# A change to a kernel

A Trainium2 kernel in raw Bass. Each change is traced through the code before it is run; then its result is given, and at the end why.

## The inputs

From the reference program:

~~~python
D_MODEL = 2048
BATCH = 1
SEQ = 256
DEPTH = 2
CHUNK = 64
N_MIXERS = 2
N_A = (DEPTH + N_MIXERS - 1) // N_MIXERS
N_B = DEPTH // N_MIXERS
NORM_EPS = 1e-6
SGU_BLOCK = 128
SGU_WIDTH = 2 * D_MODEL
SGU_GROUPS = 16
SGU_GROUP_DIM = SGU_WIDTH // SGU_GROUPS
MLA_HEADS = 16
Q_LORA_RANK = 448
KV_LORA_RANK = 512
QK_NOPE_DIM = 128
QK_ROPE_DIM = 64
V_HEAD_DIM = 128
MLA_WIDTH = MLA_HEADS * V_HEAD_DIM
ROPE_THETA = 10000.0
Q_BLOCK = 128
DEPTH_2 = 1
HG_HEADS = 8
HG_KDIM = 128
HG_VDIM = 128
HG_QF = HG_HEADS * HG_KDIM
HG_WIDTH = HG_HEADS * HG_VDIM
HG_CHUNK = 64
AT_HEADS = 16
AT_KV_HEADS = 2
AT_HEAD_DIM = 64
AT_GROUP = AT_HEADS // AT_KV_HEADS
AT_WIDTH = AT_HEADS * AT_HEAD_DIM
AT_KV_WIDTH = AT_KV_HEADS * AT_HEAD_DIM
WINDOW = 128
BLOCK = 128
D_FF = 4 * D_MODEL
EPS = 1e-6
SPLIT_SIZES = (HG_QF, HG_QF, HG_WIDTH, HG_WIDTH, AT_WIDTH, AT_KV_WIDTH, AT_KV_WIDTH, D_MODEL, D_MODEL)
D_IN = sum(SPLIT_SIZES)
_drawn_inputs = setup_inputs
def setup_inputs(seed=0):
    out = dict(first_inputs(seed))
    for name, value in second_inputs(seed + 1).items():
        if name != "x":
            out[name + "_2"] = value
    return out
def setup_inputs(seed=0):
    import zlib
    import numpy as np
    out = dict(_drawn_inputs(seed))
    spreads = {}
    factors = {'ada_b': 2.765,
     'sgu_norm_g': 5.411,
     'sgu_b_s': 4.506,
     'mla_q_norm_g': 7.779,
     'mla_kv_norm_g': 3.465,
     'q_norm_2': 3.831,
     'k_norm_2': 5.216,
     'sinks_2': 27.317}
    for name, (base, spread) in spreads.items():
        noise = np.random.default_rng([zlib.crc32(name.encode()), seed]).standard_normal(out[name].shape)
        drawn = base * np.exp(spread * noise) if base else spread * noise
        out[name] = __import__('jax').numpy.asarray(drawn.astype(out[name].dtype))
    for name, factor in factors.items():
        out[name] = (out[name] * factor).astype(out[name].dtype)
    return out
~~~

## The kernel

This version passes the check below. Parts that the changes do not touch are left out, as marked.

~~~python
from contextlib import ExitStack, contextmanager
import concourse.bass as bass
import numpy as np
from concourse import mybir
ALU = mybir.AluOpType
ACT = mybir.ActivationFunctionType
F32 = mybir.dt.float32
F32R = mybir.dt.float32r
BF16 = mybir.dt.bfloat16
U32 = mybir.dt.uint32
AX = mybir.AxisListType.X
P = 128
T = 2
S = 256
D = 2048
KT = D // P
W2 = 4096
NB = 512
EPS = 1e-6
RAWS = 4
CHUNKS = 4
CW = 1024
AHEAD = 3
LAND = 80
# ... lines 25 to 27 left out
C_ID, C_TRI, C_ROPE, C_MASK, C_DIST, C_SLOPE, C_END = 0, 128, 256, 512, 896, 1280, 1296
A_C, A_PRE, A_POST, A_MIX, A_FFN, A_KVG, A_ROWS = 0, 16, 48, 80, 96, 112, 116
B_ADA, B_BS, B_QG, B_ROWS = 0, 96, 112, 116
def constants():
# ... lines 32 to 50 left out
    def __init__(self, base=0):
        self.base, self.each, self.turn = base, 0, None
    def at(self, more=0):
        v = self.base + more
        return v if self.turn is None else self.turn * self.each + v
# ... lines 56 to 58 left out
        self.raw, self.chunk, self.acc, self.stg, self.tg, self.ada, self.nrm, self.dv, self.ac, self.po, self.head, self.swa, self.hg, self.sq, self.kept, self.bsq, self.sums = self.by.values()
@contextmanager
def turns(eng, n, n_turns, **each):
# ... lines 62 to 64 left out
            c.each, c.turn = each.get(k, 0), i
        yield i
    wrong = {k: c.base - start[k] for k, c in n.by.items() if c.base - start[k] != c.each and not (k == "raw" and c.base == start[k])}
# ... lines 68 to 75 stand in the diff
STAGED = PARTIAL + 2 * 59
BEFORE_FFN = STAGED - 8 * 8
LAST_BANKS = 0
SPATIAL = (0, 4, 1, 5, 2, 6, 3, 7)
HEADS = 16
HEADS_C = 2 * HEADS_W
# ... lines 82 to 95 left out
PIECES = ((0, 0), (0, 1), (1, 0), (1, 1), (0, 2), (1, 2), (0, 3), (1, 3))
PAIRS = tuple((t, p) for t in range(2) for p in range(4)) + tuple((t, p) for p in range(4, 8) for t in range(2))
TILE_PAIRS = tuple((t, p) for t in range(2) for p in range(8))
def turned_place(k):
# ... lines 100 to 105 stand in the diff
    return ADA_HEAD + PHASES * PHASE_A + g + (min(g, MIXED) - FIRST) // 2 + min(max(g - HEADS_W, 0), 32) // 2 + (g == MIXED - 1)
def build(nc, d, out):
    ctx = ExitStack()
    with ctx:
        def sb(name, shape, dt=F32):
            return ctx.enter_context(nc.sbuf_tensor(name, shape, dt))
        def sem(name):
            return ctx.enter_context(nc.semaphore(name))
        cst = sb("cst", [P, C_END])
        va, vb = sb("va", [P, A_ROWS]), sb("vb", [P, B_ROWS])
        mod = sb("mod", [P, 2, 48])
        cond = sb("cond", [P, KT])
        hscale = sb("hscale", [P, KT])
        gpost = sb("gpost", [P, KT])
        ones = sb("ones", [P, 1])
        rows = sb("rows", [P, 272])
        ss, var, sd, rstd = (sb(k, [P, T]) for k in ("ss", "var", "sd", "rstd"))
        bss = sb("bss", [P, T, 4])
        xss = sb("xss", [P, T, 4])
        early = sb("early", [P, 1])
        cnt = sb("cnt", [P, T, 8, 6])
        agg, nmr = sb("agg", [P, 2 * T]), sb("nmr", [P, T])
        tick = sb("tick", [P, RAWS + 1])
        a_hi = ctx.enter_context(nc.sbuf_tensor("a_hi", [P, KT, S], F32R, align_bytes=2 * CW))
        a_lo = ctx.enter_context(nc.sbuf_tensor("a_lo", [P, KT, S], F32R, align_bytes=2 * CW))
# ... lines 131 to 135 left out
        raw = sb("raw", [P, RAWS, 2 * CW])
        stage = sb("stage", [P, T, NB])
        tf = sb("tf", [P, 2, NB])
        acc, acc_s, acc_b = sb("acc", [P, NB]), sb("acc_s", [P, NB]), sb("acc_b", [P, NB])
        with nc.sbuf_tensor("ws", [P, 16, P], F32) as ws, nc.sbuf_tensor("wt", [P, 16, P], F32) as wt, \
                nc.sbuf_tensor("gain", [P, W2], F32) as gain:
            xt = gain[:, :].rearrange("p (k s) -> p k s", k=KT)
        with ExitStack() as over:
            def ov(name, shape):
                return over.enter_context(nc.sbuf_tensor(name, shape, F32))
# ... lines 146 to 158 left out
            nrm = ov("nrm", [P, 3, T, 18])
# ... lines 160 to 172 left out
        junk = stage[:, :, :].rearrange("p t n -> p (t n)").bitcast(BF16)
# ... lines 174 to 179 left out
        ident = cst[:, C_ID:C_ID + P]
        tri = cst[:, C_TRI:C_TRI + P]
        ps = ctx.enter_context(nc.psum_tensor("ps", [P, 8, NB], F32))
# ... lines 183 to 191 stand in the diff
        v_ready, ln_done, sp_turned, sp_kept, sp_mixed, vm_act, vm_vec = (sem(k) for k in ("v_ready", "ln_done", "sp_turned", "sp_kept", "sp_mixed", "vm_act", "vm_vec"))
        gain_cols, gate_rows, x_updated = sem("gain_cols"), sem("gate_rows"), sem("x_updated")
        dv_step, po_step = sem("dv_step"), sem("po_step")
        c_ready, kr_kept = sem("c_ready"), sem("kr_kept")
        m_qn_kept, m_kn_kept, m_v_kept, m_roped, m_scored, m_maxed, m_exped, m_turned, m_ptk, m_pv, m_rcp, m_out = (
            sem(k) for k in ("m_qn_kept", "m_kn_kept", "m_v_kept", "m_roped", "m_scored", "m_maxed", "m_exped", "m_turned", "m_ptk", "m_pv", "m_rcp", "m_out"))
        y_ready = sem("y_ready")
        q_cur, w_scored, w_maxed, w_exped, w_turned, w_ptk, w_pv, w_rcp, w_out = (
            sem(k) for k in ("q_cur", "w_scored", "w_maxed", "w_exped", "w_turned", "w_ptk", "w_pv", "w_rcp", "w_out"))
        h_in, h_fg, h_log, h_turned, h_cumk, h_diff, h_exp, h_prod, h_amm, h_am, h_ktk, h_upd, h_st, h_om, h_sq, h_v1, h_sd1, h_done = (
            sem(f"h_{k}") for k in ("in", "fg", "log", "turned", "cumk", "diff", "exp", "prod", "amm", "am", "ktk", "upd", "st", "om", "sq", "v1", "sd1", "done"))
        q_ss, q_sd, q_normed, q_turned, q_kept = (sem(k) for k in ("q_ss", "q_sd", "q_normed", "q_turned", "q_kept"))
        stored, ws_landed, ln_scaled = sem("stored"), sem("ws_landed"), sem("ln_scaled")
        vu_done = sem("vu_done")
        block_sq, gate_kept, y_gated = sem("block_sq"), sem("gate_kept"), sem("y_gated")
        half_done, x_done = sem("half_done"), sem("x_done")
        xt_kept, rounded, scales, centred = sem("xt_kept"), sem("rounded"), sem("scales"), sem("centred")
# ... lines 209 to 212 left out
        def kslab(w, r, col, width=NB, kts=4):
            return w.rearrange("(k p) n -> p k n", p=P)[:, kts * r:kts * (r + 1), bass.ds(col, width)]
        def load(sp, n, *parts):
            k = n.raw.base % RAWS
            sp.wait_ge(raw_free, n.raw.at(1))
            for place, source, adds in parts:
                sp.dma_start(place(raw[:, k, :]), source).then_inc(landed[k], adds)
            n.raw.base += 1
        def whole(kts=4, width=NB):
            return lambda s: s[:, 0:kts * width].rearrange("p (k n) -> p k n", k=kts)
        def sp_block(sp, n, w, col, k0=0, slabs=4, ada=None, half=0):
# ... lines 224 to 227 left out
        def sp_pairs(sp, n, w, col, n_turns, k0=0, slabs=4, ada=None):
            per = 8 * slabs // 4 + (4 if ada is not None else 0)
            with turns(sp, n, n_turns, raw=per) as i:
                for b in range(2):
                    a = None if ada is None else (ada[0], i * NB + ada[1])
                    sp_block(sp, n, w, i * (2 * NB) + (col + b * NB), k0, slabs, a, b)
# ... lines 234 to 244 stand in the diff
                (ra[A_FFN:A_FFN + 16], d["norm_ffn_2"].rearrange("a (r q) -> (a r) q", q=P)),
                (ra[A_KVG:A_KVG + 4], d["mla_kv_norm_g"].rearrange("a (r q) -> (a r) q", q=P)),
                (rb[B_ADA:B_ADA + 96], d["ada_b"].rearrange("a (r q) -> (a r) q", q=P)),
# ... lines 248 to 265 stand in the diff
                    sp_pairs(sp, n, m, col, 2, k0=k0, ada=(ada1, (2 * j - 2) * NB) if j else (ada0, 10 * NB))
            for b in range(4):
                for g in range(4):
# ... lines 269 to 283 left out
            def head_parts(kind, i, e):
# ... lines 285 to 289 left out
                if kind == "z":
                    k0, col = i % 8 * 2, 1024 + i // 8 * NB
                    return [(lambda s: s[:, e * CW:(e + 1) * CW].rearrange("p (k n) -> p k n", k=2), wk[:, k0:k0 + 2, col:col + NB])]
                col, k0 = i // 2 * 1024, i % 2 * 2
# ... lines 294 to 297 left out
            for r in range(len(chunks) // 2):
                parts = [p for e in range(2) for p in head_parts(*chunks[2 * r + e], e)]
# ... lines 300 to 334 left out
        def hi_next(act, n, ahead=AHEAD):
            q = n.chunk.base + ahead
            r = raw_of(q)
            here = LAND * (r // RAWS + 1)
            if n.raw.turn is not None:
                here = n.raw.turn * (LAND // RAWS * n.raw.each) + here
            act.wait_ge(landed[r % RAWS], here)
            act.wait_ge(chunk_used, n.chunk.at(ahead + 1))
            nc.scalar.activation(hi[:, q % CHUNKS, :], raw[:, r % RAWS, q % 2 * CW:(q % 2 + 1) * CW],
                                 ACT.Copy).then_inc(hi_ready, 1)
        def act_steps(act, n, k, last=False):
            for s in range(k):
                if not last or s < k - AHEAD:
                    hi_next(act, n)
                n.chunk.base += 1
# ... lines 350 to 385 left out
        def act_block_squares(act, n, src, b):
            act.wait_ge(stage_free, 2 + n.stg.base)
            for t in range(T):
                act.wait_ge(block_sq, n.bsq.at(1))
                nc.scalar.activation(block_junk[:, t * NB:(t + 1) * NB], src[:, t, b * NB:(b + 1) * NB], ACT.Square,
                                     accum_out=bss[:, t, b:b + 1]).then_inc(block_sq, 1)
                n.bsq.base += 1
        def act_pairs_squared(act, n, dst, src, raws=8):
            with turns(act, n, 2, raw=raws, chunk=16, acc=4, stg=0 if dst else 4, bsq=4) as i:
                for b in range(2):
# ... lines 396 to 398 left out
                    for t in range(T):
# ... lines 400 to 404 left out
                        nc.scalar.activation(block_junk[:, t * NB:(t + 1) * NB], src[:, t, cols], ACT.Square,
                                             accum_out=bss[:, t, bass.ds(i * 2 + b, 1)]).then_inc(block_sq, 1)
                        n.bsq.base += 1
        def act_block_squared(act, n, b):
            cols = slice(b * NB, (b + 1) * NB)
            act_result(act, n, lambda t: y[:, t, cols])
            for t in range(T):
                act.wait_ge(acc_free, n.acc.at(3 + t))
                act.wait_ge(block_sq, n.bsq.at(1))
                nc.scalar.activation(gated_junk[:, t * NB:(t + 1) * NB], y[:, t, cols], ACT.Square,
                                     accum_out=bss[:, t, b:b + 1]).then_inc(block_sq, 1)
                n.bsq.base += 1
        def act_squares(act, n, src, ready=None):
            for t in range(T):
                if ready is not None:
                    act.wait_ge(x_updated, ready + t + 1)
                one = src(t)
                if n.sq.base or t:
                    act.wait_ge(n_ss, n.sq.base + t)
                nc.scalar.activation(junk[:, 0:one.shape[-1]], one, ACT.Square, accum_out=ss[:, t:t + 1]).then_inc(n_ss, 1)
            n.sq.base += 2
# ... lines 426 to 431 left out
        def act_split(act, n, groups, dst, w=P, scale=None, modulated=False, fresh=False, bank=4):
            for g in range(groups):
                if modulated:
                    n.kept.base += 1
                    act.wait_ge(t_kept, n.kept.base)
                    source = tf[0:w, n.tg.base % 2, :]
                else:
                    act.wait_ge(t_turned, n.tg.base + 1)
                    source = ps[0:w, bank + n.tg.base % 2, :]
                if g == 0 and not fresh:
                    act.wait_ge(chunk_used, n.chunk.base + CHUNKS)
                if scale is None:
                    ins = nc.scalar.activation(dst[0:w, 2 * g:2 * g + 2, :], source.rearrange("p (k s) -> p k s", k=2), ACT.Copy)
                else:
                    for e in range(2):
                        ins = nc.scalar.activation(dst[0:w, 2 * g + e, :], source[:, e * S:(e + 1) * S], ACT.Copy, scale=scale(2 * g + e))
                ins.then_inc(t_hi, 1)
                n.tg.base += 1
# ... lines 450 to 464 left out
        def act_pair(act, n, i, t, p, layer, rounds_only=False):
            act.wait_ge(t_turned, n.tg.base + 1)
            to = slice(t * P, (t + 1) * P)
            for e in range(0 if rounds_only else 2):
# ... lines 469 to 471 left out
                else:
                    if i >= 4 and e == 0:
                        act.wait_ge(t_lo, n.tg.base - 3)
                    ins = nc.scalar.activation(turned_x[:, i % 4, e, :], bank, ACT.Identity,
                                               bias=mod[:, layer, k:k + 1], scale=hscale[:, k:k + 1])
            if layer is not None:
                if not rounds_only:
                    ins.then_inc(t_kept, 1)
                n.kept.base += 1
                act.wait_ge(t_kept, n.kept.base)
                ins = nc.scalar.activation(a_hi[:, 2 * p:2 * p + 2, to], turned_x[:, i % 4, :, :], ACT.Copy)
            ins.then_inc(t_hi, 1)
            n.tg.base += 1
# ... lines 485 to 507 stand in the diff
                                                   bias=mod[:, 0, k:k + 1], scale=hscale[:, k:k + 1])
                    ins.then_inc(t_kept, 1)
                act_split(act, n, 2, a_hi[:, 4 * p:4 * p + 4, :], modulated=True, fresh=True)
            def scaled(k):
# ... lines 512 to 514 left out
                for t in range(T):
                    piece = v[:, t, g * NB:(g + 1) * NB]
                    nc.scalar.activation(piece, piece, ACT.Identity, bias=nmr[:, t:t + 1], scale=rstd[:, t:t + 1]).then_inc(ln_scaled, 1)
            def gelu(j):
                for t in range(T):
# ... lines 520 to 535 stand in the diff
                    if p == 1 and j < 4:
                        place, name = [(rows[:, 0:128], "hg_norm_2"), (rows[:, 128:192], "q_norm_2"), (rows[:, 192:256], "k_norm_2"),
                                       (rows[:, 256:272], "sinks_2")][j]
                        act.dma_start(place, d[name][0].partition_broadcast(P)).then_inc(rows_landed, 16)
# ... lines 540 to 573 left out
            for b, banks in enumerate((0, 2, 0)):
# ... lines 575 to 577 left out
                for t in range(T):
                    act.wait_ge(stage_free, n.stg.at(t + 1))
                    act.wait_ge(block_sq, n.bsq.at(1))
                    nc.scalar.activation(block_junk[:, t * NB:(t + 1) * NB], y[:, t, b * NB:(b + 1) * NB], ACT.Square,
                                         accum_out=bss[:, t, b:b + 1]).then_inc(block_sq, 1)
# ... lines 583 to 593 left out
            act.wait_ge(chunk_used, n.chunk.base + 2 + CHUNKS)
            act_tile_square(act, n, 1, 1)
            n.acc.base += 2
# ... lines 597 to 603 stand in the diff
            act_steps(act, n, 1)
            act_x_square(act, n, 1, 1, 6)
            act_pair(act, n, 2, *PAIRS[2], 1, rounds_only=True)
# ... lines 607 to 617 left out
            act.wait_ge(acc_free, 4 + n.acc.base)
# ... lines 619 to 639 left out
            def exped(h):
                act.wait_ge(m_maxed, h + 1)
                for t in range(T):
                    c0, c1 = (0, P) if t == 0 else (P, 3 * P)
                    nc.scalar.activation(m_s[:, c0:c1], m_s[:, c0:c1], ACT.Exp, bias=m_max[:, t:t + 1],
                                         accum_out=m_sum[:, t:t + 1]).then_inc(m_exped, 1)
# ... lines 646 to 862 left out
        def lo_next(dve, n, ahead=AHEAD):
            q = n.chunk.base + ahead
            r = raw_of(q)
            dve.wait_ge(hi_ready, n.chunk.at(ahead + 1))
            nc.vector.tensor_tensor(lo[:, q % CHUNKS, :], raw[:, r % RAWS, q % 2 * CW:(q % 2 + 1) * CW],
                                    hi[:, q % CHUNKS, :].bitcast(F32), ALU.subtract).then_inc(lo_ready, 1)
            if q % 2:
                raw_done(dve, n)
        def raw_done(dve, n):
            k = n.raw.base % RAWS
            nc.vector.memset(tick[:, k:k + 1], 0.0).then_inc(raw_free, 1)
            n.raw.base += 1
        def then(dve, n, ins):
            ins.then_inc(dv_step, 1)
            n.dv.base += 1
            dve.wait_ge(dv_step, n.dv.at())
        def ada_sum(dve, n, a, out=acc, chains=(ps[:, 6, :], acc_b[:, :])):
# ... lines 880 to 901 left out
        def ada_keep(dve, n, layer, col, bank=7, at=0):
            dve.wait_ge(ada_summed, n.ada.at(1))
            nc.vector.tensor_copy(mod[:, layer, bass.ds(col, 4)], ps[:, bank, at:at + 4]).then_inc(ada_kept, 1)
            n.ada.base += 1
# ... lines 906 to 912 left out
        def dve_root(dve, n, width):
            nc.vector.tensor_scalar(var[:, :], ss[:, :], 1.0 / width, EPS, ALU.mult, ALU.add).then_inc(n_var, 1)
            dve.wait_ge(n_sd, n.nrm.base + 1)
            nc.vector.reciprocal(rstd[:, :], sd[:, :]).then_inc(n_rstd, 1)
            n.nrm.base += 1
            dve.wait_ge(n_rstd, n.nrm.base)
# ... lines 919 to 976 left out
        def dve_blocks_turning(dve, n, hi_to, lo_to, ada=None):
# ... lines 978 to 1012 left out
        def dve_x_normal(dve, t, b):
            at = slice(b * NB, (b + 1) * NB)
            nc.vector.tensor_scalar(y[:, t, at], x[:, t, at], rstd[:, t:t + 1], None, ALU.mult).then_inc(n_out, 1)
# ... lines 1016 to 1023 left out
        def dve_pair(dve, n, i, t, p, layer):
# ... lines 1025 to 1035 left out
            ins.then_inc(t_lo, 1)
# ... lines 1037 to 1040 left out
        def gate_cols(dve, n, layer):
            nc.vector.tensor_tensor(gpost[:, :], mod[:, layer, 32:48], va[:, A_POST + 16 * layer:A_POST + 16 * layer + 16],
                                    ALU.mult).then_inc(gain_cols, 1)
# ... lines 1044 to 1068 stand in the diff
                nc.vector.tensor_tensor(mod[:, 0, k4], mod[:, 0, k4], vb[:, B_ADA + 4 * p:B_ADA + 4 * p + 4], ALU.add)
                then(dve, n, nc.vector.tensor_tensor(mod[:, 0, c4], mod[:, 0, c4], vb[:, B_ADA + 16 + 4 * p:B_ADA + 20 + 4 * p], ALU.add))
                nc.vector.scalar_tensor_tensor(out=hscale[:, k4], in0=mod[:, 0, c4], scalar=1.0,
                                               in1=va[:, A_PRE + 4 * p:A_PRE + 4 * p + 4], op0=ALU.add, op1=ALU.mult).then_inc(scales, 1)
            def split(p):
                n.kept.base += 2
                for g in range(2 * p, 2 * p + 2):
                    dve.wait_ge(t_hi, g + 1)
                    nc.vector.tensor_tensor(a_lo[:, 2 * g:2 * g + 2, :], tf[:, g % 2, :].rearrange("p (k s) -> p k s", k=2),
                                            a_hi[:, 2 * g:2 * g + 2, :].bitcast(F32), ALU.subtract).then_inc(t_lo, 1)
                    n.tg.base += 1
            def stats(j):
                for t in range(T):
                    dve.wait_ge(rounded, 2 * j + t + 1)
                    nc.vector.bn_stats(cnt[:, t, j, :], v[:, t, j * NB:(j + 1) * NB]).then_inc(v_ready, 1)
            def phase_sum(m):
# ... lines 1085 to 1115 stand in the diff
                    if p == 3 and j == 9:
                        dve.wait_ge(v_ready, 16)
# ... lines 1118 to 1120 left out
                        nc.vector.tensor_scalar(var[:, :], agg[:, :].rearrange("p (t k) -> p t k", k=2)[:, :, 1], 1.0, EPS, ALU.mult, ALU.add).then_inc(n_var, 1)
                    if p == 3 and j == 10:
                        dve.wait_ge(n_sd, n.nrm.base + 1)
                        nc.vector.reciprocal(rstd[:, :], sd[:, :]).then_inc(n_rstd, 1)
                        n.nrm.base += 1
                        dve.wait_ge(n_rstd, n.nrm.base)
                        nc.vector.scalar_tensor_tensor(out=nmr[:, :], in0=agg[:, :].rearrange("p (t k) -> p t k", k=2)[:, :, 0], scalar=-1.0,
                                                       in1=rstd[:, :], op0=ALU.mult, op1=ALU.mult).then_inc(centred, 1)
            def biased(g):
                dve.wait_ge(sp_mixed, 2 * SPATIAL.index(g) + 2)
# ... lines 1131 to 1243 left out
            def turned(h):
                dve.wait_ge(m_exped, 2 * (h + 1))
                nc.vector.reciprocal(m_rec, m_sum).then_inc(m_rcp, 1)
                dve.wait_ge(m_turned, h + 1)
                nc.vector.tensor_copy(m_pt, ps[:, 7, 0:384]).then_inc(m_ptk, 1)
            def ada_due():
                done = n.chunk.base + AHEAD - HEADS_C
# ... lines 1251 to 1256 stand in the diff
            dve_steps(dve, n, 1)
            ada_due()
            dve_split(dve, n, 2, b_hi, b_lo, 112, scale=lambda k: vb[0:112, B_QG + k:B_QG + k + 1])
# ... lines 1260 to 1683 left out
        def pe_chunk(pe, n, x2, s, k0, kts, width, first, last):
            c = n.chunk.base % CHUNKS
            pe.wait_ge(hi_ready, n.chunk.at(1))
            for t in range(T):
                for j in range(kts):
                    w = slice(j * (CW // kts), j * (CW // kts) + width)
                    for x, begins in ((x2[0], first and j == 0), (x2[1], False)):
                        nc.tensor.matmul(ps[:, 2 * s + t, 0:width], x[:, k0 + j, t * P:(t + 1) * P], hi[:, c, w], start=begins, stop=False)
            pe.wait_ge(lo_ready, n.chunk.at(1))
            for t in range(T):
                for j in range(kts):
                    w = slice(j * (CW // kts), j * (CW // kts) + width)
                    ins = nc.tensor.matmul(ps[:, 2 * s + t, 0:width], x2[0][:, k0 + j, t * P:(t + 1) * P], lo[:, c, w],
                                           start=False, stop=last and j == kts - 1)
            ins.then_inc(chunk_used, 1)
            n.chunk.base += 1
        def pe_block(pe, n, x2, kts=KT, k0=0, step=2, width=NB, extra=None, place=lambda k: k, ends=True):
            pe.wait_ge(acc_free, n.acc.at(2))
            s = n.acc.base // 2 % 2
            for c in range(kts // step):
                pe_chunk(pe, n, x2, s, place(k0 + c * step), step, width, c == 0, ends and (c + 1) * step == kts)
                if extra and c in extra:
                    extra[c]()
            n.acc.base += 2
        def pe_ada(pe, n, acc=acc, bank=7, at=0):
            pe.wait_ge(ada_acc, n.ada.at(1))
            pe.wait_ge(ada_kept, n.ada.at(1))
            for q in range(4):
                ins = nc.tensor.matmul(ps[:, bank, at + q:at + q + 1], acc[:, q * P:(q + 1) * P], ones[:, :], start=True, stop=True)
            ins.then_inc(ada_summed, 1)
            n.ada.base += 1
        def pe_pairs(pe, n, x2, n_turns, ada=False, gate=False):
# ... lines 1716 to 1737 left out
        def pe_group(pe, n, src, g, sem, count, bank=4):
# ... lines 1739 to 1745 left out
        def pe_blocks_turning(pe, n, x2, src, ready, ada=False, stays=False):
# ... lines 1747 to 1762 left out
        def pe_tile_chunk(pe, n, x2, s, k0, kts, width, t, ahead, begins, ends):
# ... lines 1764 to 1766 left out
            parts = [slice(j * (CW // kts), j * (CW // kts) + width) for j in range(kts)]
# ... lines 1768 to 1775 left out
        def pe_by_tiles(pe, n, x2, s, places, kts=2, width=NB, begins=False, ends=False, tells=False, before=None):
# ... lines 1777 to 1786 left out
        def pe_pair(pe, n, i, t, p, normal, free, freed):
            pe.wait_ge(n_out, normal)
            if i >= 4:
                pe.wait_ge(free, freed + i - 3)
            for e in range(2):
                k = 2 * p + e
                ins = nc.tensor.transpose(ps[:, 4 + i % 4, e * P:(e + 1) * P], y[:, t, k * P:(k + 1) * P], ident)
            ins.then_inc(t_turned, 1)
            n.tg.base += 1
# ... lines 1796 to 1801 left out
        def cols(buf, k0=0):
            return lambda t, k: buf[:, t, k0 + k * P:k0 + (k + 1) * P]
        @block.tensor
        def _(pe):
# ... lines 1806 to 1834 stand in the diff
                        if j:
                            pe.wait_ge(sp_kept, j)
# ... lines 1837 to 1840 left out
            def spatial(g):
                done = SPATIAL.index(g)
                for t in range(T):
                    pe.wait_ge(ln_done, 2 * done + t + 1)
                    pe.wait_ge((vm_act, vm_vec)[t], done)
# ... lines 1846 to 1871 left out
            pe.wait_ge(acc_free, n.acc.at(2))
# ... lines 1873 to 1875 left out
            pe.wait_ge(acc_free, n.acc.at())
            block_in(0)
            for c in range(4):
                pe_chunk(pe, n, A, 1, 2 * c, 2, NB, False, False)
            pe_by_tiles(pe, n, A, 1, range(8, 16, 2), ends=True, tells=True, before={(1, 0): columns})
# ... lines 1881 to 1887 stand in the diff
            for i in range(4):
                pair(i)
            pe.wait_ge(acc_free, n.acc.at())
# ... lines 1891 to 2004 left out
            def last_turned():
                pe.wait_ge(t_lo, n.tg.base)
                pe.wait_ge(ada_kept, 1 + n.ada.base)
# ... lines 2008 to 2012 left out
            pe.wait_ge(acc_free, n.acc.at(2))
            banks = n.acc.base // 2 % 2
            for c in range(4):
                pe_chunk(pe, n, B, banks, turned_place(2 * c), 2, NB, c == 0, False)
# ... lines 2017 to 2023 stand in the diff
            pe_by_tiles(pe, n, A, 1 - banks, range(0, 16, 4), kts=4, width=256, begins=True, ends=True, before={
                (0, 0): lambda: split_of(1), (0, 1): lambda: (pairs(4, 5), split_of(3)), (0, 2): lambda: (pairs(6, 7), split_of(5)),
                (0, 3): lambda: (pairs(8, 9), split_of(7)), (1, 0): lambda: (pairs(10, 11), split_of(9)),
# ... lines 2027 to 2036 left out
                    ins.then_inc(q_turned, 1)
            pe_block(pe, n, A)
# ... lines 2039 to 2044 stand in the diff
                        ins = nc.tensor.transpose(ps[:, 4 + g % 4, e * S + t * P:e * S + (t + 1) * P], src(t, 2 * (g % 4) + e), ident)
                ins.then_inc(t_turned, 1)
                n.tg.base += 1
# ... lines 2048 to 2051 left out
            def mixed_turn(half, last=False):
                def w_scores(e):
# ... lines 2054 to 2057 left out
                    mm(ps[:, 4, P:3 * P], qt_cur[r, P:S], kt_all[r, half, :], start=True, stop=True).then_inc(w_scored, 1)
# ... lines 2059 to 2182 left out
~~~

## The check

Each version is built for the chip and then run in the instruction-level simulator with its race detector on. The run must end, and the outputs must be finite and agree with the reference within bounds. A version can fail by a data race, a semaphore race, a deadlock, NaN or inf, wrong values, a read of memory that it has not written, or a refusal by the build. The simulator fills memory that was never written with NaN and refuses most reads of bytes that still belong to an earlier tile.

## Change 1, to the kernel above

~~~diff
--- before.py
+++ after.py
@@ -68,8 +68,11 @@
     assert not wrong, wrong
     for k, c in n.by.items():
         c.turn, c.base = None, start[k] + n_turns * c.each
-ADA_HEAD = 8
 PHASES, PHASE_W, PHASE_A = 4, 12, 8
+HALVES, HALF_A = 2, 4
+ADA_HEAD = HALVES * HALF_A
+BY_VECTOR = ((2, 2, 2, 2), (4, 4, 4, 2))
+PARTS = ((0, 5), (32, 2))
 FIRST = PHASES * PHASE_W
 MIXED, HEADS_W = 128, 137
 PARTIAL = 2 * 3 * PHASE_W
@@ -100,6 +103,10 @@
     return k + 8 if k < 8 else k - 4 if k < 12 else k - 12
 def raw_of(chunk):
     g = chunk // 2
+    if g < HALVES:
+        return HALF_A + g * (HALF_A + 1)
+    if g < PHASE_W:
+        return ADA_HEAD + g + min(g - 1, PHASE_A)
     if g < FIRST:
         j = g % PHASE_W
         return ADA_HEAD + g // PHASE_W * (PHASE_W + PHASE_A) + j + min(j, PHASE_A)
@@ -183,9 +190,11 @@
         landed = [sem(f"raw_landed{k}") for k in range(RAWS)]
         raw_free, hi_ready, lo_ready, chunk_used = (sem(k) for k in ("raw_free", "hi_ready", "lo_ready", "chunk_used"))
         acc_free, stage_free = sem("acc_free"), sem("stage_free")
-        small_landed, x_landed, gain_landed, rows_landed = (sem(k) for k in ("small_landed", "x_landed", "gain_landed", "rows_landed"))
+        small_landed, gain_landed, rows_landed = (sem(k) for k in ("small_landed", "gain_landed", "rows_landed"))
+        x_tile = [sem(f"x_tile{t}") for t in range(T)]
         set_up = sem("set_up")
-        vec_turned, vec_kept, cond_ready = sem("vec_turned"), sem("vec_kept"), sem("cond_ready")
+        vec_turned, cond_ready = sem("vec_turned"), sem("cond_ready")
+        c_landed, ident_landed, cst_landed, c_turned, ada_read = (sem(k) for k in ("c_landed", "ident_landed", "cst_landed", "c_turned", "ada_read"))
         ada_acc, ada_summed, ada_kept = sem("ada_acc"), sem("ada_summed"), sem("ada_kept")
         t_turned, t_kept, t_hi, t_lo = (sem(k) for k in ("t_turned", "t_kept", "t_hi", "t_lo"))
         n_ss, n_var, n_sd, n_rstd, n_out = (sem(k) for k in ("n_ss", "n_var", "n_sd", "n_rstd", "n_out"))
@@ -234,11 +243,16 @@
         @block.sync
         def _(sp):
             n = Counts()
-            sp.wait_ge(set_up, 2)
-            sp.dma_start(cst[:, :], d["constants"]).then_inc(small_landed, 16)
+            sp.dma_start(stage[0:KT, 0, 0:P], d["c"].rearrange("a (r q) -> (a r) q", q=P)).then_inc(c_landed, 16)
+            w = d["sgu_w_in"][0]
+            ada0, ada1 = d["ada_w"][0], d["ada_w"][1]
+            def half_sums(h, a):
+                part = lambda m: lambda s: s.rearrange("p (k m n) -> p k m n", k=4, m=2)[:, :, m, :]
+                load(sp, n, (part(0), kslab(ada0, a, h * S, S), LAND - 16), (part(1), kslab(ada0, a, D + h * S, S), 16))
+            for a in range(3):
+                half_sums(0, a)
             ra, rb = tf[:, 0, 0:P], tf[:, 0, P:2 * P]
             small = [
-                (ra[A_C:A_C + 16], d["c"].rearrange("a (r q) -> (a r) q", q=P)),
                 (ra[A_PRE:A_PRE + 32], d["pre_g"].rearrange("a (r q) -> (a r) q", q=P)),
                 (ra[A_POST:A_POST + 32], d["post_g"].rearrange("a (r q) -> (a r) q", q=P)),
                 (ra[A_MIX:A_MIX + 16], d["norm_mix_2"].rearrange("a (r q) -> (a r) q", q=P)),
@@ -248,18 +262,31 @@
                 (rb[B_BS:B_BS + 16], d["sgu_b_s"].rearrange("a g t -> (a g) t")),
                 (rb[B_QG:B_QG + 4, 0:112], d["mla_q_norm_g"].rearrange("a (r q) -> (a r) q", q=112)),
             ]
+            sp.wait_ge(set_up, 2)
             for place, source in small:
                 sp.dma_start(place, source).then_inc(small_landed, 16)
-            w = d["sgu_w_in"][0]
-            ada0, ada1 = d["ada_w"][0], d["ada_w"][1]
-            for a in range(8):
-                load(sp, n, (whole(), kslab(ada0, a % 4, a // 4 * 4 * NB), LAND))
+            half_sums(0, 3)
+            def pair_block(h):
+                sp.wait_ge(ada_read, 1 if h == 0 else 4)
+                block_of = lambda e: lambda s: s[:, e * CW:(e + 1) * CW].rearrange("p (k n) -> p k n", k=2)
+                load(sp, n, (block_of(0), kslab(w, h, W2, NB, 2), LAND - 16), (block_of(1), kslab(w, h, W2 + NB, NB, 2), 16))
+            def phase_ada(p, a):
+                col = p + 1 + a // 4 * 4 if p < 3 else 8 + a // 4
+                if (p, a) == (0, 1):
+                    sp.wait_ge(ada_read, 5)
+                load(sp, n, (whole(), kslab(ada0, a % 4, col * NB), LAND))
+            pair_block(0)
+            for a in range(HALF_A):
+                sp.wait_ge(ada_read, min(a + 2, 4))
+                half_sums(1, a)
+            pair_block(1)
+            phase_ada(0, 0)
             for p in range(PHASES):
-                for j in range(PHASE_W):
+                for j in range(HALVES if p == 0 else 0, PHASE_W):
                     load(sp, n, (whole(), kslab(w, p, W2 + j * NB if j < 8 else (j - 8) * NB), LAND))
-                    if j < PHASE_A:
-                        col = p + 1 + j // 4 * 4 if p < 3 else 8 + j // 4
-                        load(sp, n, (whole(), kslab(ada0, j % 4, col * NB), LAND))
+                    a = j - 1 if p == 0 else j
+                    if a < PHASE_A:
+                        phase_ada(p, a)
             wo = d["sgu_w_out"][0]
             for j, (m, col, k0) in enumerate(((w, 2 * W2, 0), (w, D, 0), (w, 2 * W2 + D, 0), (wo, 0, 0), (wo, 0, 4))):
                 if j < 4:
@@ -485,23 +512,33 @@
         @block.scalar
         def _(act):
             n = Counts()
+            act.dma_start(cst[:, C_ID:C_ID + P], d["constants"][:, C_ID:C_ID + P]).then_inc(ident_landed, 16)
             for t in range(T):
-                act.dma_start(x[:, t, :], d["x"][0, t * P:(t + 1) * P, :]).then_inc(x_landed, 16)
-            act.wait_ge(vec_kept, 1)
-            nc.scalar.activation(cond[:, :], va[:, A_C:A_C + KT], ACT.Silu).then_inc(cond_ready, 1)
-            act.wait_ge(x_landed, 32)
-            act_squares(act, n, lambda t: x[:, t, :])
+                act.dma_start(x[:, t, :], d["x"][0, t * P:(t + 1) * P, :]).then_inc(x_tile[t], 16)
+            act.wait_ge(c_turned, 1)
+            nc.scalar.activation(cond[:, :], ps[:, 7, P // 2:P // 2 + KT], ACT.Silu).then_inc(cond_ready, 1)
+            for t in range(T):
+                act.wait_ge(x_tile[t], 16)
+                if t:
+                    act.wait_ge(n_ss, t)
+                nc.scalar.activation(junk, x[:, t, :], ACT.Square, accum_out=ss[:, t:t + 1]).then_inc(n_ss, 1)
+            n.sq.base += 2
             act_root(act, n)
-            act.wait_ge(n_rstd, n.nrm.base)
-            for t in range(T):
-                nc.scalar.activation(y[:, t, :], x[:, t, :], ACT.Copy, scale=rstd[:, t:t + 1]).then_inc(n_out, 1)
-            for g in range(8):
+            def turned_kept(g):
                 act.wait_ge(t_turned, g + 1)
-                nc.scalar.activation(xt[:, 2 * g:2 * g + 2, :], ps[:, 3 + g % 2, :].rearrange("p (k s) -> p k s", k=2), ACT.Copy).then_inc(xt_kept, 1)
+                nc.scalar.activation(xt[:, 2 * g:2 * g + 2, :], ps[:, 4 + g % 2, :].rearrange("p (k s) -> p k s", k=2), ACT.Copy).then_inc(xt_kept, 1)
+            def half_modulated(h):
+                act.wait_ge(scales, h + 1)
+                act.wait_ge(xt_kept, h + 1)
+                for k in range(2 * h, 2 * h + 2):
+                    ins = nc.scalar.activation(tf[:, h, k % 2 * S:(k % 2 + 1) * S], xt[:, k, :], ACT.Identity,
+                                               bias=mod[:, 0, k:k + 1], scale=hscale[:, k:k + 1])
+                ins.then_inc(t_kept, 1)
+                act_split(act, n, 1, a_hi[:, 2 * h:2 * h + 2, :], modulated=True, fresh=True)
             def modulated(p):
-                act.wait_ge(scales, p + 1)
-                if p:
-                    act.wait_ge(t_lo, 2 * p)
+                act.wait_ge(scales, p + 2)
+                act.wait_ge(xt_kept, 8)
+                act.wait_ge(t_lo, 2 * p)
                 for g in range(2 * p, 2 * p + 2):
                     for k in range(2 * g, 2 * g + 2):
                         ins = nc.scalar.activation(tf[:, g % 2, k % 2 * S:(k % 2 + 1) * S], xt[:, k, :], ACT.Identity,
@@ -520,16 +557,23 @@
                     act.wait_ge(stage_free, 2 + PARTIAL - 2 * PHASE_W + 2 * j + t + 1)
                     place = v[:, t, j * NB:(j + 1) * NB] if j < 8 else y[:, t, (j - 8) * NB:(j - 7) * NB]
                     nc.scalar.activation(place, place, ACT.Gelu).then_inc(rounded, 1)
+            turned_kept(0)
+            turned_kept(1)
             hi_next(act, n, 0)
-            modulated(0)
-            for k in range(1, AHEAD):
-                hi_next(act, n, k)
+            half_modulated(0)
+            turned_kept(2)
+            hi_next(act, n, 1)
+            for g in range(3, 8):
+                turned_kept(g)
+            hi_next(act, n, 2)
+            half_modulated(1)
             for p in range(PHASES):
                 for j in range(PHASE_W):
-                    act_steps(act, n, 2)
+                    act_steps(act, n, (3, 1)[j] if p == 0 and j < HALVES else 2)
                     if p == 0 and j == 2:
                         act.dma_start(ws[:, :, :], d["sgu_w_s"][0].rearrange("g t s -> t g s")).then_inc(ws_landed, 16)
-                    if p < 3 and j == 9:
+                        act.dma_start(cst[:, C_TRI:C_END], d["constants"][:, C_TRI:C_END]).then_inc(cst_landed, 16)
+                    if p < 3 and j == (10 if p == 0 else 9):
                         modulated(p + 1)
                         if p == 2:
                             act.dma_start(gain[:, :], d["sgu_norm_g"][0].partition_broadcast(P)).then_inc(gain_landed, 16)
@@ -597,7 +641,7 @@
             act_tile_root(act, n, 0)
             act_steps(act, n, 1)
             act_tile_root(act, n, 1)
-            act.wait_ge(scales, 5)
+            act.wait_ge(scales, 6)
             act_pair(act, n, 0, *PAIRS[0], 1)
             act_pair(act, n, 1, *PAIRS[1], 1)
             act_x_square(act, n, 1, 0, 5)
@@ -1044,25 +1088,69 @@
         @block.vector
         def _(dve):
             n = Counts()
-            dve.wait_ge(vec_turned, 1)
-            nc.vector.tensor_copy(va[:, :], ps[:, 4, 0:A_ROWS]).then_inc(vec_kept, 1)
-            nc.vector.tensor_copy(vb[:, :], ps[:, 4, P:P + B_ROWS]).then_inc(vec_kept, 1)
+            early = (ps[:, 6, :], ps[:, 5, :])
+            def half_sum(h, a):
+                k = n.raw.base % RAWS
+                dve.wait_ge(landed[k], LAND * (n.raw.base // RAWS + 1))
+                kts = BY_VECTOR[h][a]
+                for j in range(kts):
+                    w, c = raw[:, k, j * NB:(j + 1) * NB], cond[:, 4 * a + j:4 * a + j + 1]
+                    if a == j == 0:
+                        if h:
+                            dve.wait_ge(ada_acc, h)
+                        ins = nc.vector.tensor_scalar(ps[:, 6, :], w, c, None, ALU.mult)
+                    else:
+                        dve.wait_ge(dv_step, n.dv.at())
+                        done = a == HALF_A - 1 and j == kts - 1
+                        ins = nc.vector.scalar_tensor_tensor(out=(acc, acc_s)[h][:, :] if done else ps[:, 6, :], in0=w, scalar=c, in1=ps[:, 6, :],
+                                                             op0=ALU.mult, op1=ALU.add)
+                    if a == HALF_A - 1 and j == kts - 1:
+                        ins.then_inc(ada_acc, 1)
+                        n.sums.base += 1
+                    else:
+                        ins.then_inc(dv_step, 1)
+                        n.dv.base += 1
+                raw_done(dve, n)
+            def half_modulated(h):
+                pair = lambda a: a.rearrange("p (m k) -> p m k", m=2)[:, :, 2 * h:2 * h + 2]
+                dve.wait_ge(ada_summed, h + 1)
+                at, parts = PARTS[h]
+                then(dve, n, nc.vector.tensor_reduce(agg[:, :], ps[:, 7, at:at + 4 * parts].rearrange("p (a q) -> p q a", q=4), AX, ALU.add))
+                nc.vector.tensor_tensor(pair(mod[:, 0, 0:32]), agg[:, :].rearrange("p (m k) -> p m k", m=2),
+                                        pair(vb[:, B_ADA:B_ADA + 32]), ALU.add).then_inc(ada_kept, 1)
+                n.ada.base += 1
+                dve.wait_ge(ada_kept, 1 + n.ada.base)
+                k2 = slice(2 * h, 2 * h + 2)
+                nc.vector.scalar_tensor_tensor(out=hscale[:, k2], in0=mod[:, 0, 16 + 2 * h:18 + 2 * h], scalar=1.0,
+                                               in1=va[:, A_PRE + 2 * h:A_PRE + 2 * h + 2], op0=ALU.add, op1=ALU.mult).then_inc(scales, 1)
+            def half_split(h):
+                n.kept.base += 1
+                dve.wait_ge(t_hi, h + 1)
+                nc.vector.tensor_tensor(a_lo[:, 2 * h:2 * h + 2, :], tf[:, h, :].rearrange("p (k s) -> p k s", k=2),
+                                        a_hi[:, 2 * h:2 * h + 2, :].bitcast(F32), ALU.subtract).then_inc(t_lo, 1)
+                n.tg.base += 1
+            def normal_block(b):
+                for t in range(T):
+                    dve_x_normal(dve, t, b)
             dve.wait_ge(cond_ready, 1)
-            early = (ps[:, 6, :], ps[:, 5, :])
-            ada_sum(dve, n, 0, acc, early)
+            half_sum(0, 0)
+            half_sum(0, 1)
             n.sq.base += 2
             dve.wait_ge(n_ss, n.sq.base)
-            nc.vector.tensor_scalar(var[:, :], ss[:, :], 1.0 / D, EPS, ALU.mult, ALU.add).then_inc(n_var, 1)
-            ada_sum(dve, n, 1, acc, early)
-            dve.wait_ge(n_sd, n.nrm.base + 1)
-            nc.vector.reciprocal(rstd[:, :], sd[:, :]).then_inc(n_rstd, 1)
-            n.nrm.base += 1
-            ada_sum(dve, n, 2, acc, early)
-            ada_sum(dve, n, 3, acc, early)
-            for a in range(3):
-                ada_sum(dve, n, a, acc_s, early)
-            ada_keep(dve, n, 0, 0)
-            ada_sum(dve, n, 3, acc_s, early)
+            dve_root(dve, n, D)
+            normal_block(0)
+            half_sum(0, 2)
+            normal_block(1)
+            dve.wait_ge(vec_turned, 1)
+            nc.vector.tensor_copy(va[:, :], ps[:, 3, 0:A_ROWS])
+            nc.vector.tensor_copy(vb[:, :], ps[:, 3, P:P + B_ROWS])
+            half_sum(0, 3)
+            half_modulated(0)
+            lo_next(dve, n, 0)
+            half_split(0)
+            normal_block(2)
+            lo_next(dve, n, 1)
+            normal_block(3)
             def modulated(p):
                 dve.wait_ge(ada_kept, 1 + n.ada.base)
                 k4, c4 = slice(4 * p, 4 * p + 4), slice(16 + 4 * p, 20 + 4 * p)
@@ -1085,31 +1173,31 @@
                 j = m % PHASE_W
                 if m < FIRST and j < PHASE_A:
                     ada_sum(dve, n, j % 4, (acc, acc_s)[j // 4], early)
-            lo_next(dve, n, 0)
-            ada_keep(dve, n, 0, 16)
-            modulated(0)
-            split(0)
-            lo_next(dve, n, 1)
-            phase_sum(0)
+            for a in range(HALF_A):
+                half_sum(1, a)
+            half_modulated(1)
+            half_split(1)
             lo_next(dve, n, 2)
+            dve.wait_ge(xt_kept, 8)
             for p in range(PHASES):
                 for j in range(PHASE_W):
                     lo_next(dve, n)
                     n.chunk.base += 1
-                    phase_sum(p * PHASE_W + j + 1)
+                    phase_sum(j if p == 0 and j < PHASE_W - 1 else p * PHASE_W + j + 1)
                     lo_next(dve, n)
                     n.chunk.base += 1
                     n.acc.base += 2
-                    if j in (5, 8):
-                        ada_keep(dve, n, 0, (4 * p + 4 if p < 3 else 32) + ((16 if p < 3 else 4) if j == 8 else 0))
+                    later = int(p == 0)
+                    if j - later in (5, 8):
+                        ada_keep(dve, n, 0, (4 * p + 4 if p < 3 else 32) + ((16 if p < 3 else 4) if j - later == 8 else 0))
                     if p == 1 and 1 <= j < 5:
                         dve.wait_ge(sp_turned, j)
                         bank = ps[:, 4, :].rearrange("p (g t) -> p g t", g=4)
                         nc.vector.tensor_copy(wt[:, 4 * j - 4:4 * j, 64:128], bank[:, :, 64:128])
                         nc.vector.tensor_copy(wt[0:64, 4 * j - 4:4 * j, 0:64], bank[0:64, :, 0:64]).then_inc(sp_kept, 1)
-                    if p < 3 and j == 8:
+                    if p < 3 and j == 8 + later:
                         modulated(p + 1)
-                    if p < 3 and j == 9:
+                    if p < 3 and j == 9 + later:
                         split(p + 1)
                     if p == 3 and 2 <= j < 10:
                         stats(j - 2)
@@ -1251,6 +1339,7 @@
                 if done % 4 == 0:
                     ada_sum(dve, n, done // 4 % 4 - 1 if done % 16 else 3, acc, (acc_s[:, :], acc_b[:, :]))
             dve.wait_ge(chunk_used, n.chunk.base + CHUNKS)
+            dve.wait_ge(cst_landed, 16)
             rotate(6, 0, m_kr[0:64], kr_kept)
             dve_steps(dve, n, 1)
             ada_due()
@@ -1806,29 +1895,71 @@
             n = Counts()
             mm = nc.tensor.matmul
             A, B = (a_hi, a_lo), (b_hi, b_lo)
-            pe.wait_ge(small_landed, 160)
-            nc.tensor.transpose(ps[:, 4, 0:A_ROWS], tf[0:A_ROWS, 0, 0:P], cst[0:A_ROWS, C_ID:C_ID + A_ROWS])
-            nc.tensor.transpose(ps[:, 4, P:P + B_ROWS], tf[0:B_ROWS, 0, P:2 * P], cst[0:B_ROWS, C_ID:C_ID + B_ROWS]).then_inc(vec_turned, 1)
-            pe.wait_ge(vec_kept, 2)
-            pe.wait_ge(n_out, 2)
-            for g in range(8):
+            pe.wait_ge(c_landed, 16)
+            pe.wait_ge(ident_landed, 16)
+            nc.tensor.transpose(ps[:, 7, P // 2:P // 2 + KT], stage[0:KT, 0, 0:P], cst[0:KT, C_ID:C_ID + KT]).then_inc(c_turned, 1)
+            def half_columns(h, a):
+                r = h * (HALF_A + 1) + a
+                kts = range(BY_VECTOR[h][a], 4)
+                pe.wait_ge(landed[r % RAWS], LAND * (r // RAWS + 1))
+                at = PARTS[h][0] + 4 * (a - 4 + PARTS[h][1] - 1)
+                for q in range(4):
+                    for j in kts:
+                        ins = mm(ps[:, 7, at + q:at + q + 1], raw[:, r % RAWS, j * NB + q * P:j * NB + (q + 1) * P],
+                                 cond[:, 4 * a + j:4 * a + j + 1], start=(j == kts[0]), stop=(j == 3))
+                ins.then_inc(ada_read, 1)
+            def half_total(h):
+                pe.wait_ge(ada_acc, h + 1)
+                at = PARTS[h][0] + 4 * (PARTS[h][1] - 1)
+                for q in range(4):
+                    ins = mm(ps[:, 7, at + q:at + q + 1], (acc, acc_s)[h][:, q * P:(q + 1) * P], ones[:, :], start=True, stop=True)
+                ins.then_inc(ada_summed, 1)
+                n.ada.base += 1
+            def turned(g):
+                pe.wait_ge(n_out, 2 * (g // 2 + 1))
                 if g >= 2:
                     pe.wait_ge(xt_kept, g - 1)
                 for k in range(2 * g, 2 * g + 2):
                     for t in range(T):
-                        ins = nc.tensor.transpose(ps[:, 3 + g % 2, k % 2 * S + t * P:k % 2 * S + (t + 1) * P], y[:, t, k * P:(k + 1) * P], ident)
+                        ins = nc.tensor.transpose(ps[:, 4 + g % 2, k % 2 * S + t * P:k % 2 * S + (t + 1) * P], y[:, t, k * P:(k + 1) * P], ident)
                 ins.then_inc(t_turned, 1)
-            pe_ada(pe, n)
-            pe_ada(pe, n, acc_s)
-            pe.wait_ge(xt_kept, 8)
+            pe.wait_ge(cond_ready, 1)
+            pe.wait_ge(set_up, 2)
+            half_columns(0, 0)
+            half_columns(0, 1)
+            turned(0)
+            turned(1)
+            half_columns(0, 2)
+            pe.wait_ge(small_landed, 128)
+            nc.tensor.transpose(ps[:, 3, 0:A_ROWS], tf[0:A_ROWS, 0, 0:P], cst[0:A_ROWS, C_ID:C_ID + A_ROWS])
+            nc.tensor.transpose(ps[:, 3, P:P + B_ROWS], tf[0:B_ROWS, 0, P:2 * P], cst[0:B_ROWS, C_ID:C_ID + B_ROWS]).then_inc(vec_turned, 1)
+            half_columns(0, 3)
+            half_total(0)
+            turned(2)
+            turned(3)
+            pe.wait_ge(t_lo, 1)
+            pe.wait_ge(acc_free, n.acc.at(4))
+            pe_chunk(pe, n, A, 0, 0, 2, NB, True, False)
+            turned(4)
+            turned(5)
+            pe_chunk(pe, n, A, 1, 0, 2, NB, True, False)
+            turned(6)
+            turned(7)
+            half_columns(1, 3)
+            half_total(1)
             for p in range(PHASES):
                 n.tg.base += 2
                 n.kept.base += 2
                 pe.wait_ge(t_lo, n.tg.base)
                 for j in range(PHASE_W):
-                    pe_block(pe, n, A, kts=4, k0=4 * p)
-                    if j in (3, 7):
-                        pe_ada(pe, n, acc if j == 3 else acc_s)
+                    if p == 0 and j < HALVES:
+                        pe_chunk(pe, n, A, j, 2, 2, NB, False, True)
+                        n.acc.base += 2
+                    else:
+                        pe_block(pe, n, A, kts=4, k0=4 * p)
+                    later = int(p == 0)
+                    if j - later in (3, 7):
+                        pe_ada(pe, n, acc if j - later == 3 else acc_s)
                     if p == 1 and j < 4:
                         if j == 0:
                             pe.wait_ge(ws_landed, 16)
@@ -1881,7 +2012,7 @@
             n.acc.base += 2
             kept0 = n.kept.base
             split0 = n.tg.base
-            normal = lambda t, p: 2 + PIECES.index((t, p // 2)) + 1
+            normal = lambda t, p: 8 + PIECES.index((t, p // 2)) + 1
             pair = lambda i: pe_pair(pe, n, i, *PAIRS[i], normal(*PAIRS[i]), t_kept, kept0)
             split = lambda i: pe.wait_ge(t_lo, split0 + i + 1)
             n.kept.base += 16
@@ -2017,7 +2148,7 @@
             pe_by_tiles(pe, n, B, banks, [turned_place(k) for k in range(8, 16, 2)], ends=True, tells=True)
             n.acc.base += 2
             turned0 = n.tg.base
-            pairs = lambda *which: [pe_pair(pe, n, i, *TILE_PAIRS[i], 10 + i // 2 + 1, t_lo, turned0) for i in which]
+            pairs = lambda *which: [pe_pair(pe, n, i, *TILE_PAIRS[i], 16 + i // 2 + 1, t_lo, turned0) for i in which]
             split_of = lambda i: pe.wait_ge(t_lo, turned0 + i + 1)
             pairs(0, 1, 2, 3)
             pe.wait_ge(acc_free, n.acc.at(2))
@@ -2039,6 +2170,7 @@
             pe_block(pe, n, A, extra={5: lambda: heads_turned(0, 3)})
             pe.wait_ge(q_kept, 3)
             pe.wait_ge(h_a_zero, 1)
+            pe.wait_ge(cst_landed, 16)
             def turned_head(g, src):
                 for e in range(2):
                     for t in range(T):
~~~

### Trace

1. The hunks in order.
- Constants: `HALVES, HALF_A = 2, 4`, `ADA_HEAD` still 8, `BY_VECTOR`, `PARTS`.
- `raw_of`: new branches for g < 12.
- Semaphores: `x_landed` becomes `x_tile[t]`. `vec_kept` goes; `c_landed`, `ident_landed`, `cst_landed`, `c_turned`, `ada_read` come.
- SP: `c` lands in `stage`, then half slabs, small vectors, pair blocks and phase 0.
- ACT: identity and x DMAs, `cond` from bank 7, `xt` from banks 4 and 5, `half_modulated`, steps (3, 1), `modulated(1)` at j = 10, tail of `cst` loaded at p = 0, j = 2, `scales` 5 to 6.
- DVE: `half_sum` in bank 6, `half_modulated`, normal blocks into `y`, keeps shifted by one block in phase 0.
- PE: partial columns in bank 7, vectors in bank 3, first four chunks by pairs, `n_out` bases 2 to 8 and 10 to 16, one `cst_landed` wait.

2. Do SP's slab order and `raw_of` agree? SP loads half 0 as raws 0..3, pair block 0 as 4, half 1 as 5..8, pair block 1 as 9, `phase_ada(0,0)` as 10. Then j=2 gives block 11 and ada 12, j=3 gives 13 and 14, j=8 gives 23 and 24, and j=9..11 give 25, 26, 27. `raw_of` returns 4 for g=0, 9 for g=1, 8+2+1=11 for g=2, 8+8+7=23 for g=8, 8+11+8=27 for g=11, and 28 for g=12. They agree, and later groups are unchanged.

3. Does DVE free them in that order? `half_sum(0,*)` frees 0..3, `lo_next(1)` frees 4, `half_sum(1,*)` frees 5..8. The first loop step has q=3 and frees 9, and `phase_sum(0)` takes 10. At j=1, q=5 frees 11 and the ada sum takes 12. At j=7, q=17 frees 23 and the sum takes 24. At j=10, q=23 frees 27. At j=11, q=25 frees 28 and `phase_sum(12)` takes 29. Nothing is skipped.

4. PE now reads raw slabs too, yet of the two only DVE increments `raw_free`. Can SP overwrite under PE? Raw 4 over 0 waits `ada_read` 1. Raws 5, 6, 7 over 1, 2, 3 wait 2, 3, 4. PE's fifth read is raw 8 (`r = 1*5+3`), and raw 12, the next in slot 0, waits `ada_read` 5. Every PE read is covered.

5. Landing counts: each two-part load adds 64 + 16 = 80. Raw 4 needs `landed[0]` at 160 and raw 8 needs 240. Full totals are awaited; the Trainium skill's DMA page warns that when two DMAs in flight share a semaphore, a wait for a lower count can pass before one of them has fully landed. The small vectors are now eight DMAs, 128, as waited.

6. Column arithmetic. Half 0 writes bank 7 at 0, 4, 8, 12, with the total at 16: 5 parts, 20 columns. Half 1 has only a=3 with a PE share, at 32, and its total at 36: 2 parts. DVE takes j below `BY_VECTOR` and PE the rest. The slab holds 256 shift columns and 256 scale columns per k, so q=0,1 are shift and q=2,3 scale. `agg` is [P,4], split as m=2, k=2, into `mod` at 2h and 16+2h. Correct.

7. Do `start=True` groups in bank 7 destroy one another? Each q closes its group before the next opens. The Trainium skill's PSUM page says `first_mm` clears bits, not data, so finished columns stay. Banks 0,1 and 2,3 hold the open pair groups, and the transposes between go to banks 4 and 5.

8. Bank conflicts. Bank 7: ACT reads `cond` input, then PE waits `cond_ready`. DVE reduces half 0 after `ada_summed` 1, and PE's next write there follows `wait_ge(t_lo, 1)`, which DVE raises after the reduce was awaited through `dv_step`. Bank 3: the copies to `va`, `vb` precede the same `t_lo`; chunk 1 writes bank 3 only later. Banks 4 and 5: `turned(g)` waits `xt_kept` g-1. The `early` chain uses bank 5, and DVE waits `xt_kept` 8 before the first `ada_sum`.

9. Same-engine reads on DVE. `va` and `vb` are copied with no increment. Between them and their readers stand `half_sum(0,3)`, whose second op waits on its first, and the `ada_summed` wait. Running sums in bank 6 wait `dv_step` each time, and half 1's first write waits `ada_acc` 1. `agg` goes through `then`; `mod` goes through `ada_kept` 2 for h=0 and 3 for h=1, with the initial 1 that `1 + n.ada.base` in `modulated` already assumes.

10. Could the prologue deadlock? PE `turned(0)` needs `n_out` 2, which needs the root from ACT, which needs x, `c_turned` and `n_var` from DVE, raised after `half_sum(0,1)`. DVE waits `vec_turned` after `normal_block(1)`; PE reaches those transposes after `half_columns(0,2)`, with no need of later DVE work. `t_lo` 1 needs `hi_next(0)` (raw 4) and `t_hi` 1, and ACT reaches both after `t_turned` 2. `turned(5)` needs `xt_kept` 4, and ACT has only `hi_next(1)`, on raw 4, in front. ACT's `hi_next(2)` needs raw 9, so `raw_free` 10, which is `half_sum(1,0)`; DVE gets there freely. `half_sum(1,3)` needs raw 8, freed by raw 4 at `lo_next(1)`. No cycle.

11. Pair order in the matmuls. Chunks are (block 0, k 0..1), (block 1, k 0..1), (block 0, k 2..3), (block 1, k 2..3). PE runs s=0, 1, then s=j with k0=2 and `last` true. Block 0 ends at the third chunk, so ACT takes 3 steps, then 1. `acc_free` 4 at base 0 is the initial stock implied by `at(2)` with two double banks. j=2 finds base 4, s=0. Good.

12. The shifted keeps in phase 0: PE sums at j=4 and 8, after DVE finished at j=3 and 7. DVE keeps at 6 and 9, modulates at 9, splits at 10. ACT modulates at 10, after hi up to q=24, and DVE's lo reaches 24 before its split. `scales` is 2 after the halves, 3 to 5 after phases, and 6 for layer 1. `n_out` is 8 now instead of 2, so 8 and 16 are right.

13. Buffers: `stage` holds c until `c_turned`, and only then does ACT write `junk` over it, so that closes. `y` is now written by DVE; ACT's later writes follow `t_turned`. Does dropping c leave `tf` rows 0..15, columns 0..127, unwritten while the transpose still reads `tf[0:A_ROWS, 0, 0:P]`? The passing code already left rows 112..115, columns 112..127 of `rb` without a DMA, so `tf` must be filled somewhere before `set_up`. That line is left out, so how far it reaches cannot be read. The small DMAs still wait `set_up` 2.

14. `cst` tail: `rotate` on DVE and the later PE work wait `cst_landed`. Other users are in omitted lines and cannot be judged.

15. Weighing: every printed count, bank and slot closes. The riskiest new access is PE's read of raw slabs, closed by the `ada_read` waits in SP. What remains is the unseen extent of the `tf` fill and unseen readers of `cst`. No fault stands on printed lines, so the forecast is a pass.

Verdict before the run: it passes the check (chance of passing: 77 in 100).

### Result

The version passed the check. It also gave the right result on a Trainium2 chip.

## Why change 1 passed

A near version failed with a data race:

~~~text
RaceCondition: Single-core race (core 0)
READ(gain) without proper synchronization with prior op WRITE(gain) which is Activation instruction #8, but this READ is only synchronized with Activation instructions through #7.
Prior Instruction I-2025 : ACT Activation wait:S[t_turned]>=1 out=[dt.float32@gain_set:[[4096, 128], [1, 512]]] in=[dt.float32@ps_set+2048:[[4096, 128], [1, 512]], 0, 1, 0] func=ActivationFunctionType.Copy  update:S[xt_kept]++1
[cut]
~~~

From that version to this one:

~~~diff
--- before.py
+++ after.py
@@ -530,4 +530,5 @@
             def half_modulated(h):
                 act.wait_ge(scales, h + 1)
+                act.wait_ge(xt_kept, h + 1)
                 for k in range(2 * h, 2 * h + 2):
                     ins = nc.scalar.activation(tf[:, h, k % 2 * S:(k % 2 + 1) * S], xt[:, k, :], ACT.Identity,
@@ -537,4 +538,5 @@
             def modulated(p):
                 act.wait_ge(scales, p + 2)
+                act.wait_ge(xt_kept, 8)
                 act.wait_ge(t_lo, 2 * p)
                 for g in range(2 * p, 2 * p + 2):
~~~

The risk sits on the Scalar queue. `turned_kept(0)` writes `xt[:, 0:2, :]`, and `half_modulated(0)` reads it back. `xt` is a view of `gain`.

Before the change, `modulated(0)` had no `xt_kept` wait. PE ran all eight transpose groups first, the last waiting `xt_kept` 6, and only then `pe_ada`. So `scales` 1 carried the order for k = 0..3.

Now `half_total(0)` precedes `turned(2)`, PE's first `xt_kept` wait, and DVE has waited on none either. `scales` 1 therefore says nothing about the copy. `act.wait_ge(xt_kept, h + 1)` closes this: value 1 covers k = 0, 1, and value 2 covers k = 2, 3.

The near version lacked the wait. Its message names a `gain` write waiting `t_turned` >= 1 from `ps_set+2048` (bank 4), updating `xt_kept`: `turned_kept(0)`. The reader is not printed; likely it is `half_modulated(0)`.

For h = 1, `turned(7)` waits `xt_kept` 6 before `half_total(1)`. For `modulated(p)`, `dve.wait_ge(xt_kept, 8)` precedes `scales` 3. Those two look covered already; not run with them alone removed.

The deciding rule is the message's: issue order on Activation does not synchronise a read with an earlier write. The Trainium skill's VectorE page measures stale same-engine reads, on ScalarE for an accumulator output used as `scale`. Harm from this pair on a chip: not run.

The trace in hindsight. The forecast was right. But the deciding place was missed. Step 9 checks same-engine reads on DVE only, and step 10 follows ACT only for deadlock, so neither asks what orders `half_modulated(0)` after `turned_kept(0)`. Step 15 ranks PE's raw slab reads as riskiest. The near version broke at `xt` instead, so the pass was reached with one real risk unclosed.

Recounts hold: raws 4, 9, 11, 23, 27, 28; landings 160 and 240; eight small DMAs, 128; parts at 16 and 36.

Steps 13 and 14 rest on left-out lines. The pass settles both doubts for the checker: no NaN arrives through `tf`, and no unseen reader meets an unloaded `cst` tail.

To carry over. When a change moves a producer's transposes after the step that raises a semaphore such as `scales`, recheck each read that relied on that chain, including a Scalar read of what an earlier Scalar instruction wrote. Name the semaphore wait that carries the write's completion.
